# A change to a kernel

A Trainium2 kernel in Tile. Each change is traced through the code before it is run; then its result is given, and at the end why.

## The inputs

From the reference program:

~~~python
D_MODEL = 1024
BATCH = 1
SEQ = 256
DEPTH = 2
N_A_LAYERS = DEPTH // 2
N_B_LAYERS = DEPTH - N_A_LAYERS
N_DENSE = (DEPTH + 1) // 2
N_MOE = DEPTH // 2
CONV_K = 31
N_HEADS = 16
HEAD_DIM = D_MODEL // N_HEADS
MOBA_BLOCK = 256
MOBA_TOPK = 3
Q_CHUNK = 32
D_FF = ((8 * D_MODEL // 3 + 255) // 256) * 256
N_EXPERTS = 8
TOP_K_EXPERTS = 2
D_FF_EXPERT = 7 * D_MODEL // 2
ALPHA = (2.0 * DEPTH) ** 0.25
BETA = (8.0 * DEPTH) ** -0.25
LN_EPS = 1e-5
NEG_INF = -1e30
ADA_INIT = 0.5
kernel_name = "yoco_conformer_moba_deepnorm_moe"
_drawn_inputs = setup_inputs
def setup_inputs(seed: int = 0) -> dict:
    key = jax.random.key(seed)
    ks = jax.random.split(key, 32)
    D = D_MODEL
    def nrm(k, shape, std):
        return jax.random.normal(k, shape, dtype=jnp.float32) * std
    return {
        "x": nrm(ks[0], (BATCH, SEQ, D), 1.0),
        "c": nrm(ks[1], (BATCH, D), 1.0),
        "ada_w": nrm(ks[2], (DEPTH, D, 6 * D), ADA_INIT * D ** -0.5),
        "ada_b": nrm(ks[3], (DEPTH, 6 * D), 0.01),
        "ln_g": 1.0 + nrm(ks[4], (DEPTH, 2, D), 0.05),
        "ln_b": nrm(ks[5], (DEPTH, 2, D), 0.01),
        "conv_in_w": nrm(ks[6], (N_A_LAYERS, D, 2 * D), D ** -0.5),
        "conv_in_b": nrm(ks[7], (N_A_LAYERS, 2 * D), 0.01),
        "conv_dw_w": nrm(ks[8], (N_A_LAYERS, CONV_K, D), CONV_K ** -0.5),
        "conv_dw_b": nrm(ks[9], (N_A_LAYERS, D), 0.01),
        "conv_norm_g": 1.0 + nrm(ks[10], (N_A_LAYERS, D), 0.05),
        "conv_norm_b": nrm(ks[11], (N_A_LAYERS, D), 0.01),
        "conv_out_w": nrm(ks[12], (N_A_LAYERS, D, D), BETA * D ** -0.5),
        "conv_out_b": nrm(ks[13], (N_A_LAYERS, D), 0.01),
        "kv_ada_w": nrm(ks[14], (D, 2 * D), ADA_INIT * D ** -0.5),
        "kv_ada_b": nrm(ks[15], (2 * D,), 0.01),
        "w_kv": nrm(ks[16], (D, 2 * D), D ** -0.5),
        "w_q": nrm(ks[17], (N_B_LAYERS, D, D), D ** -0.5),
        "w_o": nrm(ks[18], (N_B_LAYERS, D, D), BETA * D ** -0.5),
        "ffn_w13": nrm(ks[19], (N_DENSE, D, 2 * D_FF), D ** -0.5),
        "ffn_w2": nrm(ks[20], (N_DENSE, D_FF, D), BETA * D_FF ** -0.5),
        "router_w": nrm(ks[21], (N_MOE, D, N_EXPERTS), D ** -0.5),
        "router_b": nrm(ks[22], (N_MOE, N_EXPERTS), 0.01),
        "moe_w13": nrm(ks[23], (N_MOE, N_EXPERTS, D, 2 * D_FF_EXPERT), D ** -0.5),
        "moe_w2": nrm(ks[24], (N_MOE, N_EXPERTS, D_FF_EXPERT, D), BETA * D_FF_EXPERT ** -0.5),
    }
def setup_inputs(seed=0):
    import zlib
    import numpy as np
    out = dict(_drawn_inputs(seed))
    spreads = {}
    factors = {'ada_b': 3.382,
     'conv_in_b': 5.185,
     'conv_dw_b': 4.795,
     'conv_norm_g': 2.732,
     'conv_norm_b': 20.804,
     'conv_out_b': 3.24,
     'kv_ada_b': 5.922,
     'router_b': 3.058}
    for name, (base, spread) in spreads.items():
        noise = np.random.default_rng([zlib.crc32(name.encode()), seed]).standard_normal(out[name].shape)
        drawn = base * np.exp(spread * noise) if base else spread * noise
        out[name] = jnp.asarray(drawn.astype(out[name].dtype))
    for name, factor in factors.items():
        out[name] = (out[name] * factor).astype(out[name].dtype)
    return out
~~~

## The kernel

This version passes the check below. Parts that the changes do not touch are left out, as marked.

~~~python
import math
from contextlib import ExitStack
import numpy as np
import concourse.bass as bass
import concourse.tile as tile
from concourse import mybir
from concourse.masks import make_identity
from concourse._compat import with_exitstack
F32 = mybir.dt.float32
F32R = mybir.dt.float32r
I32 = mybir.dt.int32
U32 = mybir.dt.uint32
AF = mybir.ActivationFunctionType
ALU = mybir.AluOpType
AX = mybir.AxisListType
P = 128
D = 1024
KB = D // P
S = 256
NT = S // P
CK = 31
H = 16
DH = 64
FF = 2816
NE = 8
FE = 3584
CAP = 128
ALPHA = (2.0 * 2) ** 0.25
EPS = 1e-5
SLOPES = [2.0 ** (-8.0 * (h + 1) / H) for h in range(H)]
MASKED = 2.56e32
_INS = ["x", "c", "ada_w", "ada_b", "ln_g", "ln_b", "conv_in_w", "conv_in_b", "conv_dw_w", "conv_dw_b",
        "conv_norm_g", "conv_norm_b", "conv_out_w", "conv_out_b", "kv_ada_w", "kv_ada_b", "w_kv", "w_q",
        "w_o", "ffn_w13", "ffn_w2", "router_w", "router_b", "moe_w13", "moe_w2"]
PE_CONV_BLOCKS = (2, 5, 7)
@with_exitstack
def build(ctx: ExitStack, tc: tile.TileContext, a: dict, dbg: dict | None = None):
    nc = tc.nc
    cpool = ctx.enter_context(tc.tile_pool(name="cpool", bufs=1))
    wraw = ctx.enter_context(tc.tile_pool(name="wraw", bufs=6))
    wsp = ctx.enter_context(tc.tile_pool(name="wsp", bufs=3))
    act = ctx.enter_context(tc.tile_pool(name="act", bufs=1))
    tmp = ctx.enter_context(tc.tile_pool(name="tmp", bufs=2))
    small = ctx.enter_context(tc.tile_pool(name="small", bufs=2))
    psum = ctx.enter_context(tc.tile_pool(name="psum", bufs=4, space=bass.MemoryType.PSUM))
    def dump(name, ap):
        if dbg is not None and name in dbg:
            nc.sync.dma_start(dbg[name], ap)
    def mmps(name, shape=(P, 512)):
        t = psum.tile([P, 512], F32, tag="mm", name=name)
        return t
    def accps(name):
        return psum.tile([P, 512], F32, tag="acc", name=name)
    ident = cpool.tile([P, P], F32, name="ident")
    make_identity(nc, ident)
    ones = cpool.tile([P, P], F32, name="ones")
    nc.gpsimd.memset(ones[:], 1.0)
    sel = cpool.tile([P, 4, P], F32, name="sel")
    nc.gpsimd.memset(sel[:], 0.0)
    for g in range(4):
        nc.gpsimd.memset(sel[32 * g:32 * g + 1, g, :], 1.0)
    def load(src, shape, name):
        t = wraw.tile([P] + list(shape), F32, tag="raw", name=name)
        nc.sync.dma_start(t[:], src)
        return t
    def split(raw, shape, name):
        hi = wsp.tile([P] + list(shape), F32R, tag="whi", name=name + "_h")
        lo = wsp.tile([P] + list(shape), F32R, tag="wlo", name=name + "_l")
        nc.scalar.activation(hi[:], raw[:], AF.Copy)
        nc.vector.tensor_tensor(lo[:], raw[:], hi[:].bitcast(F32), op=ALU.subtract)
        return hi, lo
    def wtile(src, shape, name):
        return split(load(src, shape, name), shape, name)
    def mm3(out, l, r, start, stop):
        (lh, ll), (rh, rl) = l, r
        nc.tensor.matmul(out, lh, rh, start=start, stop=False)
        nc.tensor.matmul(out, ll, rh, start=False, stop=False)
        nc.tensor.matmul(out, lh, rl, start=False, stop=stop)
    rows = tmp.tile([112, P], F32, tag="h32", name="rows")
# ... lines 80 to 88 left out
    xtm = act.tile([P, NT, D], F32, tag="xtm", name="xtm")
    nc.scalar.dma_start(xtm[:], a["x"][0].rearrange("(t p) d -> p t d", p=P))
    dwrows = tmp.tile([124, 2, P], F32, tag="g32", name="dwrows")
    nc.gpsimd.dma_start(dwrows[:], a["conv_dw_w"][0].rearrange("j (k p) -> (j k) p", p=P)
                        .rearrange("(u r) p -> r u p", u=2))
    cols = cpool.tile([P, 112], F32, name="cols")
    ps = mmps("ps_cols")
    nc.tensor.transpose(ps[:, :112], rows[:], ident[:112, :112])
    nc.vector.tensor_copy(cols[:], ps[:, :112])
    C_IN_B, C_DW_B, C_NG, C_NB, C_LNG, C_LNB = 8, 24, 32, 40, 48, 80
    cact = cpool.tile([P, KB], F32, name="cact")
    nc.scalar.activation(cact[:], cols[:, 0:KB], AF.Silu)
    crep = cpool.tile([P, KB, 32], F32, name="crep")
    nc.vector.tensor_copy(crep[:], cact[:, :, None].to_broadcast([P, KB, 32]))
    dwT = cpool.tile([P, CK * KB], F32, name="dwT")
    ps = mmps("ps_dw")
    for u in range(2):
        nc.tensor.transpose(ps[:, u * 124:(u + 1) * 124], dwrows[:, u, :], ident[:124, :124])
    nc.vector.tensor_copy(dwT[:], ps[:, :248])
    def ada(w, b, name):
        bias = tmp.tile([P, 512], F32, tag="adab", name=name + "_b", bufs=1)
        nc.gpsimd.dma_start(bias[:], b.rearrange("(g n) -> g n", g=4)[:, None, :].to_broadcast([4, 32, 512]))
        ps = accps(name + "_ps")
        for k in range(KB):
            raw = load(w[k * P:(k + 1) * P, :], [2048], f"{name}_w{k}")
            for g in range(4):
                nc.tensor.matmul(ps[32 * g:32 * g + 32, :], crep[:, k, :], raw[:, g * 512:(g + 1) * 512],
                                 start=(k == 0), stop=(k == KB - 1))
        e = small.tile([P, 512], F32, tag="adae", name=name + "_e", bufs=2)
        nc.vector.tensor_tensor(e[:], ps[:], bias[:], op=ALU.add)
        return e
    def ada_cols(e, name):
        c = small.tile([P, 16], F32, tag="adac", name=name + "_c", bufs=6)
        ps = mmps(name + "_tr")
        for m in range(4):
            nc.tensor.transpose(ps[:, m * P:(m + 1) * P], e[:, m * P:(m + 1) * P], ident[:])
        nc.vector.tensor_copy(c[:].rearrange("p (g m) -> p g m", g=4),
                              ps[:].rearrange("p (m g r) -> p g m r", m=4, g=4)[:, :, :, 0])
        return c
    def gate_row(e, half, name):
        r = act.tile([P, D], F32, tag="grow", name=name, bufs=1)
        for n in range(2):
            ps = mmps(f"{name}_ps{n}")
            nc.tensor.matmul(ps[:], sel[:, 2 * half + n, :], e[:], start=True, stop=True)
            nc.scalar.activation(r[:, n * 512:(n + 1) * 512], ps[:], AF.Copy, bias=1.0)
        return r
    def row_bcast(src, name, tag="row", bufs=1):
        r = act.tile([P, D], F32, tag=tag, name=name, bufs=bufs)
        nc.gpsimd.dma_start(r[:], src[None, :].to_broadcast([P, D]))
        return r
    def affine(sc, sh, ln, name):
        A = small.tile([P, KB], F32, tag="affA", name=name + "_A", bufs=4)
        B = small.tile([P, KB], F32, tag="affB", name=name + "_B", bufs=4)
        if ln is None:
            nc.vector.tensor_scalar(A[:], sc, 1.0, None, op0=ALU.add)
            nc.vector.tensor_copy(B[:], sh)
        else:
            g = cols[:, C_LNG + 8 * ln:C_LNG + 8 * ln + 8]
            b = cols[:, C_LNB + 8 * ln:C_LNB + 8 * ln + 8]
            nc.vector.scalar_tensor_tensor(A[:], sc, 1.0, g, op0=ALU.add, op1=ALU.mult)
            nc.vector.scalar_tensor_tensor(B[:], sc, 1.0, b, op0=ALU.add, op1=ALU.mult)
            nc.vector.tensor_tensor(B[:], B[:], sh, op=ALU.add)
        return A, B
    def pair8(name, tag, shape=(KB, S)):
        n = {"ab": 2, "cd": 4}[tag]
        return [act.tile([P] + list(shape), F32R, tag=tag, name=f"{name}_{u}", bufs=n) for u in "hl"]
    def to_hT(src, affs, name, want32=False):
        outs = []
        for i in range(len(affs)):
            outs.append(pair8(f"{name}{i}", "cd" if i else "ab"))
        for q in range(KB // 2):
            ps = mmps(f"{name}_tr{q}")
            for j in range(2):
                for t in range(NT):
                    k = 2 * q + j
                    nc.tensor.transpose(ps[:, j * S + t * P:j * S + (t + 1) * P],
                                        src[:, t, k * P:(k + 1) * P], ident[:])
            for (A, B), (hh, hl) in zip(affs, outs):
                h32 = tmp.tile([P, 2, S], F32, tag="h32", name=f"{name}_f{q}")
                for j in range(2):
                    k = 2 * q + j
                    nc.vector.tensor_scalar(h32[:, j, :], ps[:, j * S:(j + 1) * S], A[:, k:k + 1], B[:, k:k + 1],
                                            op0=ALU.mult, op1=ALU.add)
                nc.scalar.activation(hh[:, 2 * q:2 * q + 2, :], h32[:], AF.Copy)
                nc.vector.tensor_tensor(hl[:, 2 * q:2 * q + 2, :], h32[:], hh[:, 2 * q:2 * q + 2, :].bitcast(F32),
                                        op=ALU.subtract)
        return outs
    def rstd_of(var, name, n=1):
        if n == 1:
            w = small.tile([P, 3, n], F32, tag="lnw", name=name + "_w", bufs=4)
        else:
            w = tmp.tile([P, 3, n], F32, tag="gm", name=name + "_w")
        v, t, r = w[:, 0], w[:, 1], w[:, 2]
        nc.vector.tensor_scalar(v, var, EPS, None, op0=ALU.add)
        nc.scalar.activation(t, v, AF.Sqrt)
        nc.vector.reciprocal(r, t)
        nc.vector.tensor_tensor(t, r, r, op=ALU.mult)
        nc.vector.tensor_tensor(t, t, v, op=ALU.mult)
        nc.vector.tensor_scalar(t, t, -0.5, 1.5, op0=ALU.mult, op1=ALU.add)
        nc.vector.tensor_tensor(r, r, t, op=ALU.mult)
        return r
    def post_ln(acc, G, XB, name):
        xhat = XB if acc is None else act.tile([P, NT, D], F32, tag="big0", name=name)
        for t in range(NT):
            st = small.tile([P, 2, 6], F32, tag="bnst", name=f"{name}_st{t}")
            for n in range(2):
                sl = slice(n * 512, (n + 1) * 512)
                if acc is not None:
                    nc.vector.tensor_tensor(xhat[:, t, sl], acc[t][n][:], G[:, sl], op=ALU.mult)
                    nc.vector.tensor_tensor(xhat[:, t, sl], xhat[:, t, sl], XB[:, t, sl], op=ALU.add)
                nc.vector.bn_stats(st[:, n, :], xhat[:, t, sl])
            mv = small.tile([P, 2], F32, tag="bnmv", name=f"{name}_mv{t}")
            nc.vector.bn_aggr(mv[:], st[:])
            r = rstd_of(mv[:, 1:2], f"{name}_{t}")
            nc.vector.tensor_scalar(xhat[:, t, :], xhat[:, t, :], mv[:, 0:1], r, op0=ALU.subtract, op1=ALU.mult)
        return xhat
    def next_xb(xhat, ln, name):
        l, i = divmod(ln, 2)
        xb = act.tile([P, NT, D], F32, tag="xtm", name=name)
        g = row_bcast(a["ln_g"][l, i], f"{name}_g")
        gb = g[:, None, :].to_broadcast([P, NT, D])
        nc.vector.scalar_tensor_tensor(xb[:], xhat[:], ALPHA, gb, op0=ALU.mult, op1=ALU.mult)
        b = row_bcast(a["ln_b"][l, i], f"{name}_b")
        bb = b[:, None, :].to_broadcast([P, NT, D])
        nc.vector.scalar_tensor_tensor(xb[:], bb, ALPHA, xb[:], op0=ALU.mult, op1=ALU.add)
        return xb
    def proj_tm(hT, w, name):
        acc = [[accps(f"{name}_a{t}{n}") for n in range(2)] for t in range(NT)]
        for q in range(KB // 2):
            wh, wl = wtile(w[2 * q * P:(2 * q + 2) * P, :].rearrange("(k p) n -> p k n", p=P), [2, D],
                           f"{name}_w{q}")
            for j in range(2):
                k = 2 * q + j
                for t in range(NT):
                    ts = slice(t * P, (t + 1) * P)
                    for n in range(2):
                        ns = slice(n * 512, (n + 1) * 512)
                        mm3(acc[t][n][:], (hT[0][:, k, ts], hT[1][:, k, ts]), (wh[:, j, ns], wl[:, j, ns]),
                            k == 0, k == KB - 1)
        return acc
    def colchunk(w, c0, width, name):
        r = []
        for q in range(2):
            r.append(wtile(w[q * 512:(q + 1) * 512, c0:c0 + width].rearrange("(k p) n -> p k n", p=P),
                           [4, width], f"{name}{q}"))
        return r
    def dmajor(out, wt, f0, hT):
        for k in range(KB):
            wh, wl = wt[k // 4]
            fs = slice(f0, f0 + P)
            mm3(out, (wh[:, k % 4, fs], wl[:, k % 4, fs]), (hT[0][:, k, :], hT[1][:, k, :]), k == 0, k == KB - 1)
    aw, ab = a["ada_w"], a["ada_b"]
    def ada_group(l, g, name):
        return ada(aw[l, :, g * 2048:(g + 1) * 2048], ab[l, g * 2048:(g + 1) * 2048], name)
    e00 = ada_group(0, 0, "e00")
    c00 = ada_cols(e00, "c00")
    aff = affine(c00[:, 8:16], c00[:, 0:8], None, "aff0")
    (hT,) = to_hT(xtm, [aff], "h0")
    U = act.tile([P, KB, S + CK - 1], F32, tag="big0", name="U")
    nc.gpsimd.memset(U[:, :, 0:CK - 1], 0.0)
    dw = act.tile([P, KB, S], F32, tag="cd", name="dw", bufs=4)
    win = a["conv_in_w"][0]
    def conv_block(i):
        if i in PE_CONV_BLOCKS:
            dgs = [act.tile([P, 16, P], F32, tag="cd", name=f"dg{i}_{u}", bufs=4) for u in range(2)]
            for j in range(CK):
                nc.gpsimd.tensor_scalar(dgs[j // 16][:, j % 16, :], ident[:], dwT[:, j * KB + i:j * KB + i + 1], None, op0=ALU.mult)
            ps = accps(f"cv{i}")
            for j in range(CK):
                nc.tensor.matmul(ps[:, :S], dgs[j // 16][:, j % 16, :], U[:, i, j:j + S], start=(j == 0), stop=(j == CK - 1))
            nc.scalar.activation(dw[:, i, :], ps[:, :S], AF.Identity, bias=cols[:, C_DW_B + i:C_DW_B + i + 1])
        else:
            nc.vector.tensor_scalar(dw[:, i, :], U[:, i, 0:S], dwT[:, i:i + 1], cols[:, C_DW_B + i:C_DW_B + i + 1],
                                    op0=ALU.mult, op1=ALU.add)
            for j in range(1, CK):
                nc.vector.scalar_tensor_tensor(dw[:, i, :], U[:, i, j:j + S], dwT[:, j * KB + i:j * KB + i + 1],
                                               dw[:, i, :], op0=ALU.mult, op1=ALU.add)
    for ch in range(2):
        wa = colchunk(win, ch * 512, 512, f"cia{ch}")
        wg = colchunk(win, D + ch * 512, 512, f"cig{ch}")
        for j in range(4):
            i = ch * 4 + j
            ps = mmps(f"ci{i}")
            dmajor(ps[:, 0:S], wa, j * P, hT)
            dmajor(ps[:, S:2 * S], wg, j * P, hT)
            sg = tmp.tile([P, S], F32, tag="h32", name=f"sg{i}")
            nc.scalar.activation(sg[:], ps[:, S:2 * S], AF.Sigmoid,
                                 bias=cols[:, C_IN_B + 8 + i:C_IN_B + 9 + i])
            nc.vector.scalar_tensor_tensor(U[:, i, CK - 1:], ps[:, 0:S], cols[:, C_IN_B + i:C_IN_B + i + 1], sg[:],
                                           op0=ALU.add, op1=ALU.mult)
        for j in range(4):
            conv_block(ch * 4 + j)
    dump("U", U[:, :, CK - 1:])
    dump("dw", dw[:])
    e01 = ada_group(0, 1, "e01")
    G01 = gate_row(e01, 0, "G01")
    c01 = ada_cols(e01, "c01")
    inv = cpool.tile([P, P], F32, name="inv")
    nc.gpsimd.memset(inv[:], 1.0 / D)
    psm = mmps("cn_mean")
    for k in range(KB):
        nc.tensor.matmul(psm[:, :S], inv[:], dw[:, k, :], start=(k == 0), stop=(k == KB - 1))
    sq = act.tile([P, KB, S], F32, tag="cd", name="sq", bufs=4)
    psv = mmps("cn_var")
    for k in range(KB):
        nc.vector.tensor_tensor(dw[:, k, :], dw[:, k, :], psm[:, :S], op=ALU.subtract)
        nc.scalar.activation(sq[:, k, :], dw[:, k, :], AF.Square)
        nc.tensor.matmul(psv[:, :S], inv[:], sq[:, k, :], start=(k == 0), stop=(k == KB - 1))
    rc = rstd_of(psv[:, :S], "cn", n=S)
    zh, zl = pair8("z", "ab")
    for k in range(KB):
        nc.vector.tensor_tensor(dw[:, k, :], dw[:, k, :], rc, op=ALU.mult)
        z32 = tmp.tile([P, S], F32, tag="h32", name=f"z{k}")
        nc.scalar.activation(z32[:], dw[:, k, :], AF.Silu, scale=cols[:, C_NG + k:C_NG + k + 1],
                             bias=cols[:, C_NB + k:C_NB + k + 1])
        nc.vector.tensor_copy(zh[:, k, :], z32[:])
        nc.vector.tensor_tensor(zl[:, k, :], z32[:], zh[:, k, :].bitcast(F32), op=ALU.subtract)
    bout = row_bcast(a["conv_out_b"][0], "bout")
    nc.vector.tensor_tensor(bout[:], bout[:], G01[:], op=ALU.mult)
    nc.vector.scalar_tensor_tensor(xtm[:], xtm[:], ALPHA, bout[:, None, :].to_broadcast([P, NT, D]),
                                   op0=ALU.mult, op1=ALU.add)
    acc = proj_tm((zh, zl), a["conv_out_w"][0], "cout")
    xh0 = post_ln(acc, G01, xtm, "xh0")
    dump("xh0", xh0[:])
    e02 = ada_group(0, 2, "e02")
    c02 = ada_cols(e02, "c02")
    G02 = gate_row(e02, 1, "G02")
    (hT,) = to_hT(xh0, [affine(c02[:, 0:8], c01[:, 8:16], 0, "aff1")], "h1")
    xb = next_xb(xh0, 0, "xb1")
    w13, w2 = a["ffn_w13"][0], a["ffn_w2"][0]
    acc = [[accps(f"ff_a{t}{n}") for n in range(2)] for t in range(NT)]
    def ffn_up(c0, width):
        wa = colchunk(w13, c0, width, f"fa{c0}")
        wb = colchunk(w13, FF + c0, width, f"fb{c0}")
        nb = width // P
        gt = act.tile([P, 2, nb, S], F32R, tag="cd", name=f"gt{c0}", bufs=4)
        gh, gl = gt[:, 0], gt[:, 1]
        for q in range(nb // 2):
            pa, pb = mmps(f"pa{c0}_{q}"), mmps(f"pb{c0}_{q}")
            for j in range(2):
                dmajor(pa[:, j * S:(j + 1) * S], wa, (2 * q + j) * P, hT)
            for j in range(2):
                dmajor(pb[:, j * S:(j + 1) * S], wb, (2 * q + j) * P, hT)
            s = tmp.tile([P, 512], F32, tag="h32", name=f"s{c0}_{q}")
            g = tmp.tile([P, 512], F32, tag="g32", name=f"g{c0}_{q}")
            nc.scalar.activation(s[:], pa[:], AF.Silu)
            nc.vector.tensor_tensor(g[:], s[:], pb[:], op=ALU.mult)
            ghq = gh[:, 2 * q:2 * q + 2, :].rearrange("p k s -> p (k s)")
            glq = gl[:, 2 * q:2 * q + 2, :].rearrange("p k s -> p (k s)")
            nc.scalar.activation(ghq, g[:], AF.Copy)
            nc.vector.tensor_tensor(glq, g[:], ghq.bitcast(F32), op=ALU.subtract)
        return c0, nb, gh, gl
    def ffn_down(c0, nb, gh, gl):
        for q in range(nb // 2):
            r0 = c0 + 2 * q * P
            wh, wl = wtile(w2[r0:r0 + 2 * P, :].rearrange("(k p) n -> p k n", p=P), [2, D], f"f2_{r0}")
            for j in range(2):
                fb = 2 * q + j
                for t in range(NT):
                    ts = slice(t * P, (t + 1) * P)
                    for n in range(2):
                        ns = slice(n * 512, (n + 1) * 512)
                        mm3(acc[t][n][:], (gh[:, fb, ts], gl[:, fb, ts]), (wh[:, j, ns], wl[:, j, ns]),
                            r0 + j * P == 0, r0 + j * P == FF - P)
    pend = None
    for c0 in range(0, FF, 512):
        nxt = ffn_up(c0, min(512, FF - c0))
        if pend is not None:
            ffn_down(*pend)
        pend = nxt
    ffn_down(*pend)
    xh1 = post_ln(acc, G02, xb, "xh1")
    dump("xh1", xh1[:])
    ekv = ada(a["kv_ada_w"], a["kv_ada_b"], "ekv")
    ckv = ada_cols(ekv, "ckv")
    e10 = ada_group(1, 0, "e10")
    c10 = ada_cols(e10, "c10")
    hkv, hq = to_hT(xh1, [affine(ckv[:, 8:16], ckv[:, 0:8], 1, "affkv"),
                          affine(c10[:, 8:16], c10[:, 0:8], 1, "affq")], "h2")
    xb = next_xb(xh1, 1, "xb2")
    e11 = ada_group(1, 1, "e11")
    G11 = gate_row(e11, 0, "G11")
    c11 = ada_cols(e11, "c11")
    qT = act.tile([P, KB, S], F32, tag="big0", name="qT")
    kT = act.tile([P, KB, S], F32, tag="cd", name="kT", bufs=4)
    V = act.tile([P, NT, D], F32, tag="cd", name="V", bufs=4)
    wkv, wq, wo = a["w_kv"], a["w_q"][0], a["w_o"][0]
    for ch in range(2):
        for w, hh, dst, sc in ((wq, hq, qT, DH ** -0.5), (wkv, hkv, kT, 1.0)):
            wt = colchunk(w, ch * 512, 512, f"qk{ch}{'q' if dst is qT else 'k'}")
            for q in range(2):
                ps = mmps(f"qkps{ch}{q}")
                for j in range(2):
                    dmajor(ps[:, j * S:(j + 1) * S], wt, (2 * q + j) * P, hh)
                b0 = ch * 4 + 2 * q
                nc.scalar.activation(dst[:, b0:b0 + 2, :].rearrange("p k s -> p (k s)"), ps[:], AF.Copy, scale=sc)
    acc = proj_tm(hkv, wkv[:, D:2 * D], "vproj")
    for t in range(NT):
        for n in range(2):
            nc.scalar.activation(V[:, t, n * 512:(n + 1) * 512], acc[t][n][:], AF.Copy)
    SP = [(0, P), (P, P + S)]
    dist = act.tile([P, P + S], F32, tag="dist", name="dist")
    for t in range(NT):
        ds = dist[:, SP[t][0]:SP[t][1]]
        w = SP[t][1] - SP[t][0]
        nc.gpsimd.iota(ds, pattern=[[-1, w]], base=t * P, channel_multiplier=1, allow_small_or_imprecise_dtypes=True)
        nc.gpsimd.affine_select(out=ds, in_=ds, pattern=[[-1, w]], compare_op=ALU.is_ge, fill=MASKED,
                                base=t * P, channel_multiplier=1)
    oh, ol = pair8("o", "ab")
    for hb in range(KB):
        sc = act.tile([P, 2, P + S], F32, tag="cd", name=f"sc{hb}", bufs=4)
        mx = small.tile([P, NT, 2], F32, tag="mx", name=f"mx{hb}")
        sm = small.tile([P, NT, 2], F32, tag="sm", name=f"sm{hb}")
# ... lines 402 to 409 left out
        for t, (c0, c1) in enumerate(SP):
# ... lines 411 to 416 left out
        PT = tmp.tile([P, 2, S + P], F32, tag="gm", name=f"PT{hb}")
        psT = [mmps(f"psT{hb}_{u}") for u in range(2)]
        for t, (c0, c1) in enumerate(SP):
# ... lines 420 to 424 left out
        for u in range(2):
            nc.scalar.activation(PT[:, u, :], psT[u][:, :S + P], AF.Copy)
            us = slice(u * DH, (u + 1) * DH)
            vs = slice((2 * hb + u) * DH, (2 * hb + u + 1) * DH)
            nc.tensor.matmul(pso[us, 0:S], V[:, 0, vs], PT[:, u, 0:S], start=True, stop=False)
            nc.tensor.matmul(pso[us, P:S], V[:, 1, vs], PT[:, u, S:S + P], start=False, stop=True)
        nc.scalar.activation(oh[:, hb, :], pso[:, :S], AF.Copy)
        nc.vector.tensor_tensor(ol[:, hb, :], pso[:, :S], oh[:, hb, :].bitcast(F32), op=ALU.subtract)
    acc = proj_tm((oh, ol), wo, "wo")
    xh2 = post_ln(acc, G11, xb, "xh2")
    dump("xh2", xh2[:])
    e12 = ada_group(1, 2, "e12")
    c12 = ada_cols(e12, "c12")
    G12 = gate_row(e12, 1, "G12")
    A, B = affine(c12[:, 0:8], c11[:, 8:16], 2, "aff3")
    rw = act.tile([P, KB, NE], F32, tag="rw", name="rw")
    nc.gpsimd.dma_start(rw[:], a["router_w"][0].rearrange("(k p) e -> p k e", p=P))
    rb = act.tile([P, NE], F32, tag="rb", name="rb")
    nc.gpsimd.dma_start(rb[:], a["router_b"][0][None, :].to_broadcast([P, NE]))
    psl = accps("logits")
    for q in range(KB // 2):
        ps = mmps(f"r_tr{q}")
# ... lines 447 to 450 left out
        h32 = tmp.tile([P, 2, S], F32, tag="h32", name=f"r_f{q}")
# ... lines 452 to 462 left out
    lg = small.tile([P, NT, NE], F32, tag="lg", name="lg", bufs=1)
# ... lines 464 to 466 left out
    top = small.tile([P, NT, 8], F32, tag="top", name="top", bufs=1)
    tix = small.tile([P, NT, 8], U32, tag="tix", name="tix", bufs=1)
# ... lines 469 to 471 left out
    tif = small.tile([P, NT, 8], F32, tag="tif", name="tif", bufs=1)
    nc.vector.tensor_copy(tif[:], tix[:])
    w01 = small.tile([P, 2, NT], F32, tag="w01", name="w01", bufs=1)
# ... lines 475 to 479 left out
    ioe = small.tile([P, CAP], F32, tag="ioe", name="ioe", bufs=1)
    nc.gpsimd.iota(ioe[:], pattern=[[1, CAP]], base=0, channel_multiplier=0, allow_small_or_imprecise_dtypes=True)
    M = small.tile([P, NT, NE], F32, tag="M", name="M", bufs=1)
    gates = small.tile([P, NT, NE], F32, tag="gates", name="gates", bufs=1)
    m1 = small.tile([P, NT, NE], F32, tag="m1", name="m1", bufs=1)
# ... lines 485 to 492 left out
    tri = cpool.tile([P, P], F32, name="tri")
# ... lines 494 to 502 left out
    pos = small.tile([P, NT, NE], F32, tag="pos", name="pos", bufs=1)
    nc.vector.tensor_scalar(m1[:], M[:], -4096.0, 4096.0, op0=ALU.mult, op1=ALU.add)
    nc.vector.tensor_tensor(pos[:], m1[:], psp[:, 0:2 * NE].rearrange("p (t e) -> p t e", t=NT), op=ALU.add)
    pos2 = small.tile([P, NT, NE], F32, tag="pos2", name="pos2", bufs=1)
    nc.vector.tensor_scalar(pos2[:], pos[:], -float(CAP), None, op0=ALU.add)
    cmax = small.tile([P, 1], F32, tag="cmax", name="cmax", bufs=1)
    nc.vector.tensor_reduce(cmax[:], psn[:, 0:NE], axis=AX.X, op=ALU.max)
    cmi = small.tile([P, 1], I32, tag="cmi", name="cmi", bufs=1)
    nc.vector.tensor_copy(cmi[:], cmax[:])
    def gather(e0, n, posx, name):
        oneh = tmp.tile([P, NT, n, CAP], F32R, tag="oneh", name=name + "_P", bufs=1)
# ... lines 514 to 517 left out
        outs = []
        for i in range(n):
            xe = act.tile([P, 2, KB, CAP], F32R, tag="cd", name=f"{name}_x{i}", bufs=4)
            outs.append([xe[:, 0], xe[:, 1], None])
        for k in range(KB):
# ... lines 523 to 528 left out
            x32 = tmp.tile([P, n, CAP], F32, tag="h32", name=f"{name}_f{k}")
# ... lines 530 to 535 left out
        for i in range(n):
# ... lines 537 to 539 left out
            pt = act.tile([P, S], F32R, tag="pt", name=f"{name}_pt{i}", bufs=3)
# ... lines 541 to 543 left out
    def exp_up(e, j, xe):
        w = a["moe_w13"][0, e]
        wa = colchunk(w, j * 512, 512, f"ea{e}_{j}_")
        pa = mmps(f"epa{e}_{j}")
# ... lines 548 to 550 left out
        wb = colchunk(w, FE + j * 512, 512, f"eb{e}_{j}_")
        pb = mmps(f"epb{e}_{j}")
# ... lines 553 to 555 left out
        s = tmp.tile([P, 512], F32, tag="h32", name=f"es{e}_{j}")
        g = tmp.tile([P, 512], F32, tag="g32", name=f"eg{e}_{j}")
# ... lines 558 to 562 left out
        gt = tmp.tile([P, 2, 4, CAP], F32R, tag="gm", name=f"egt{e}_{j}")
        gh, gl = gt[:, 0], gt[:, 1]
# ... lines 565 to 568 left out
    oacc = {}
    def exp_down(e, j, gh, gl):
        if j == 0:
            oacc[e] = [accps(f"eo{e}_{n}") for n in range(2)]
# ... lines 573 to 583 left out
    def combine(e, pt):
        o = oacc.pop(e)
        for n in range(2):
            ns = slice(n * 512, (n + 1) * 512)
            og = tmp.tile([P, 512], F32, tag="h32", name=f"og{e}_{n}")
            nc.vector.tensor_tensor(og[:], o[n][:], G12[:, ns], op=ALU.mult)
            gm = tmp.tile([P, 2, 512], F32R, tag="gm", name=f"om{e}_{n}")
# ... lines 591 to 599 left out
        pend, xes = None, {}
# ... lines 601 to 624 left out
def kernel(**inputs):
# ... lines 626 to 632 left out
    for name in _INS:
        v = _np.ascontiguousarray(inputs[name])
        arrays[f"in_{name}_dram"] = v
        args[name] = nc.dram_tensor(f"in_{name}_dram", v.shape, _mybir.dt.from_np(v.dtype), kind="ExternalInput").ap()
    args["out"] = nc.dram_tensor("out_0_dram", (1, S, D), F32, kind="ExternalOutput").ap()
# ... lines 638 to 642 left out
~~~

## The check

Each version is built for the chip and then run in the instruction-level simulator with its race detector on. The run must end, and the outputs must be finite and agree with the reference within bounds. A version can fail by a data race, a semaphore race, a deadlock, NaN or inf, wrong values, a read of memory that it has not written, or a refusal by the build. The simulator fills memory that was never written with NaN and refuses most reads of bytes that still belong to an earlier tile. Tile gives a tile its slot at its first write; tiles of one tag take their slots in the order in which the code first writes them, while other ready work may be reordered; a deadlock over slots is found when the kernel is built.

## Change 1, to the kernel above

~~~diff
--- before.py
+++ after.py
@@ -32,7 +32,7 @@
 _INS = ["x", "c", "ada_w", "ada_b", "ln_g", "ln_b", "conv_in_w", "conv_in_b", "conv_dw_w", "conv_dw_b",
         "conv_norm_g", "conv_norm_b", "conv_out_w", "conv_out_b", "kv_ada_w", "kv_ada_b", "w_kv", "w_q",
         "w_o", "ffn_w13", "ffn_w2", "router_w", "router_b", "moe_w13", "moe_w2"]
-PE_CONV_BLOCKS = (2, 5, 7)
+PE_CONV_BLOCKS = (5, 6, 7)
 @with_exitstack
 def build(ctx: ExitStack, tc: tile.TileContext, a: dict, dbg: dict | None = None):
     nc = tc.nc
@@ -46,11 +46,12 @@
     def dump(name, ap):
         if dbg is not None and name in dbg:
             nc.sync.dma_start(dbg[name], ap)
-    def mmps(name, shape=(P, 512)):
-        t = psum.tile([P, 512], F32, tag="mm", name=name)
-        return t
+    def mmps(name):
+        return psum.tile([P, 512], F32, tag="mm", name=name, bufs=3)
     def accps(name):
         return psum.tile([P, 512], F32, tag="acc", name=name)
+    def sideps(name):
+        return psum.tile([P, 512], F32, tag="side", name=name, bufs=1)
     ident = cpool.tile([P, P], F32, name="ident")
     make_identity(nc, ident)
     ones = cpool.tile([P, P], F32, name="ones")
@@ -105,18 +106,24 @@
     for u in range(2):
         nc.tensor.transpose(ps[:, u * 124:(u + 1) * 124], dwrows[:, u, :], ident[:124, :124])
     nc.vector.tensor_copy(dwT[:], ps[:, :248])
-    def ada(w, b, name):
-        bias = tmp.tile([P, 512], F32, tag="adab", name=name + "_b", bufs=1)
-        nc.gpsimd.dma_start(bias[:], b.rearrange("(g n) -> g n", g=4)[:, None, :].to_broadcast([4, 32, 512]))
-        ps = accps(name + "_ps")
-        for k in range(KB):
-            raw = load(w[k * P:(k + 1) * P, :], [2048], f"{name}_w{k}")
-            for g in range(4):
-                nc.tensor.matmul(ps[32 * g:32 * g + 32, :], crep[:, k, :], raw[:, g * 512:(g + 1) * 512],
-                                 start=(k == 0), stop=(k == KB - 1))
-        e = small.tile([P, 512], F32, tag="adae", name=name + "_e", bufs=2)
-        nc.vector.tensor_tensor(e[:], ps[:], bias[:], op=ALU.add)
-        return e
+    class Ada:
+        def __init__(self, w, b, name):
+            self.w, self.name, self.k = w, name, 0
+            self.bias = tmp.tile([P, 512], F32, tag="adab", name=name + "_b", bufs=1)
+            nc.gpsimd.dma_start(self.bias[:], b.rearrange("(g n) -> g n", g=4)[:, None, :].to_broadcast([4, 32, 512]))
+            self.ps = sideps(name + "_ps")
+        def step(self, n=KB):
+            for k in range(self.k, min(KB, self.k + n)):
+                raw = load(self.w[k * P:(k + 1) * P, :], [2048], f"{self.name}_w{k}")
+                for g in range(4):
+                    nc.tensor.matmul(self.ps[32 * g:32 * g + 32, :], crep[:, k, :], raw[:, g * 512:(g + 1) * 512],
+                                     start=(k == 0), stop=(k == KB - 1))
+            self.k = min(KB, self.k + n)
+        def done(self):
+            self.step()
+            e = small.tile([P, 512], F32, tag="adae", name=self.name + "_e", bufs=2)
+            nc.vector.tensor_tensor(e[:], self.ps[:], self.bias[:], op=ALU.add)
+            return e
     def ada_cols(e, name):
         c = small.tile([P, 16], F32, tag="adac", name=name + "_c", bufs=6)
         ps = mmps(name + "_tr")
@@ -156,22 +163,22 @@
         outs = []
         for i in range(len(affs)):
             outs.append(pair8(f"{name}{i}", "cd" if i else "ab"))
-        for q in range(KB // 2):
-            ps = mmps(f"{name}_tr{q}")
-            for j in range(2):
-                for t in range(NT):
-                    k = 2 * q + j
-                    nc.tensor.transpose(ps[:, j * S + t * P:j * S + (t + 1) * P],
-                                        src[:, t, k * P:(k + 1) * P], ident[:])
-            for (A, B), (hh, hl) in zip(affs, outs):
-                h32 = tmp.tile([P, 2, S], F32, tag="h32", name=f"{name}_f{q}")
+        for t in range(NT):
+            ts = slice(t * P, (t + 1) * P)
+            for q in range(KB // 2):
+                ps = mmps(f"{name}_tr{t}{q}")
                 for j in range(2):
                     k = 2 * q + j
-                    nc.vector.tensor_scalar(h32[:, j, :], ps[:, j * S:(j + 1) * S], A[:, k:k + 1], B[:, k:k + 1],
-                                            op0=ALU.mult, op1=ALU.add)
-                nc.scalar.activation(hh[:, 2 * q:2 * q + 2, :], h32[:], AF.Copy)
-                nc.vector.tensor_tensor(hl[:, 2 * q:2 * q + 2, :], h32[:], hh[:, 2 * q:2 * q + 2, :].bitcast(F32),
-                                        op=ALU.subtract)
+                    nc.tensor.transpose(ps[:, j * P:(j + 1) * P], src[:, t, k * P:(k + 1) * P], ident[:])
+                for (A, B), (hh, hl) in zip(affs, outs):
+                    h32 = tmp.tile([P, 2, P], F32, tag="h32", name=f"{name}_f{t}{q}")
+                    for j in range(2):
+                        k = 2 * q + j
+                        nc.vector.tensor_scalar(h32[:, j, :], ps[:, j * P:(j + 1) * P], A[:, k:k + 1], B[:, k:k + 1],
+                                                op0=ALU.mult, op1=ALU.add)
+                    ks = slice(2 * q, 2 * q + 2)
+                    nc.scalar.activation(hh[:, ks, ts], h32[:], AF.Copy)
+                    nc.vector.tensor_tensor(hl[:, ks, ts], h32[:], hh[:, ks, ts].bitcast(F32), op=ALU.subtract)
         return outs
     def rstd_of(var, name, n=1):
         if n == 1:
@@ -180,12 +187,16 @@
             w = tmp.tile([P, 3, n], F32, tag="gm", name=name + "_w")
         v, t, r = w[:, 0], w[:, 1], w[:, 2]
         nc.vector.tensor_scalar(v, var, EPS, None, op0=ALU.add)
-        nc.scalar.activation(t, v, AF.Sqrt)
-        nc.vector.reciprocal(r, t)
-        nc.vector.tensor_tensor(t, r, r, op=ALU.mult)
-        nc.vector.tensor_tensor(t, t, v, op=ALU.mult)
-        nc.vector.tensor_scalar(t, t, -0.5, 1.5, op0=ALU.mult, op1=ALU.add)
-        nc.vector.tensor_tensor(r, r, t, op=ALU.mult)
+        nc.vector.tensor_scalar(t.bitcast(I32), v.bitcast(I32), 1, None, op0=ALU.arith_shift_right)
+        nc.vector.tensor_scalar(r.bitcast(I32), t.bitcast(I32), -1, 0x5F3759DF, op0=ALU.mult, op1=ALU.add)
+        nc.vector.tensor_scalar(v, v, -0.5, None, op0=ALU.mult)
+        for _ in range(3):
+            if n == 1:
+                nc.vector.scalar_tensor_tensor(t, r, v, r, op0=ALU.mult, op1=ALU.mult)
+            else:
+                nc.vector.tensor_tensor(t, r, r, op=ALU.mult)
+                nc.vector.tensor_tensor(t, t, v, op=ALU.mult)
+            nc.vector.scalar_tensor_tensor(r, t, 1.5, r, op0=ALU.add, op1=ALU.mult)
         return r
     def post_ln(acc, G, XB, name):
         xhat = XB if acc is None else act.tile([P, NT, D], F32, tag="big0", name=name)
@@ -212,19 +223,23 @@
         bb = b[:, None, :].to_broadcast([P, NT, D])
         nc.vector.scalar_tensor_tensor(xb[:], bb, ALPHA, xb[:], op0=ALU.mult, op1=ALU.add)
         return xb
+    def rows_tm(acc, g, tiles, nrows):
+        for t in range(NT):
+            ts = slice(t * P, (t + 1) * P)
+            for r0, b0, (wh, wl) in tiles:
+                for j in range(2):
+                    for n in range(2):
+                        ns = slice(n * 512, (n + 1) * 512)
+                        gh, gl = b0[0][:, b0[2] + j, ts], b0[1][:, b0[2] + j, ts]
+                        mm3(acc[t][n][:], (gh, gl), (wh[:, j, ns], wl[:, j, ns]), r0 + j * P == 0,
+                            r0 + j * P == nrows - P)
+    def row_tile(w, r0, name):
+        return wtile(w[r0:r0 + 2 * P, :].rearrange("(k p) n -> p k n", p=P), [2, D], f"{name}{r0}")
     def proj_tm(hT, w, name):
         acc = [[accps(f"{name}_a{t}{n}") for n in range(2)] for t in range(NT)]
-        for q in range(KB // 2):
-            wh, wl = wtile(w[2 * q * P:(2 * q + 2) * P, :].rearrange("(k p) n -> p k n", p=P), [2, D],
-                           f"{name}_w{q}")
-            for j in range(2):
-                k = 2 * q + j
-                for t in range(NT):
-                    ts = slice(t * P, (t + 1) * P)
-                    for n in range(2):
-                        ns = slice(n * 512, (n + 1) * 512)
-                        mm3(acc[t][n][:], (hT[0][:, k, ts], hT[1][:, k, ts]), (wh[:, j, ns], wl[:, j, ns]),
-                            k == 0, k == KB - 1)
+        tiles = [(q * 2 * P, (hT[0], hT[1], 2 * q), row_tile(w, q * 2 * P, name)) for q in range(KB // 2)]
+        for part in (tiles[:1], tiles[1:2], tiles[2:]):
+            rows_tm(acc, None, part, D)
         return acc
     def colchunk(w, c0, width, name):
         r = []
@@ -239,8 +254,8 @@
             mm3(out, (wh[:, k % 4, fs], wl[:, k % 4, fs]), (hT[0][:, k, :], hT[1][:, k, :]), k == 0, k == KB - 1)
     aw, ab = a["ada_w"], a["ada_b"]
     def ada_group(l, g, name):
-        return ada(aw[l, :, g * 2048:(g + 1) * 2048], ab[l, g * 2048:(g + 1) * 2048], name)
-    e00 = ada_group(0, 0, "e00")
+        return Ada(aw[l, :, g * 2048:(g + 1) * 2048], ab[l, g * 2048:(g + 1) * 2048], name)
+    e00 = ada_group(0, 0, "e00").done()
     c00 = ada_cols(e00, "c00")
     aff = affine(c00[:, 8:16], c00[:, 0:8], None, "aff0")
     (hT,) = to_hT(xtm, [aff], "h0")
@@ -276,43 +291,51 @@
                                  bias=cols[:, C_IN_B + 8 + i:C_IN_B + 9 + i])
             nc.vector.scalar_tensor_tensor(U[:, i, CK - 1:], ps[:, 0:S], cols[:, C_IN_B + i:C_IN_B + i + 1], sg[:],
                                            op0=ALU.add, op1=ALU.mult)
-        for j in range(4):
-            conv_block(ch * 4 + j)
+    e01 = ada_group(0, 1, "e01").done()
+    G01 = gate_row(e01, 0, "G01")
+    c01 = ada_cols(e01, "c01")
+    for i in range(KB):
+        conv_block(i)
     dump("U", U[:, :, CK - 1:])
     dump("dw", dw[:])
-    e01 = ada_group(0, 1, "e01")
-    G01 = gate_row(e01, 0, "G01")
-    c01 = ada_cols(e01, "c01")
     inv = cpool.tile([P, P], F32, name="inv")
     nc.gpsimd.memset(inv[:], 1.0 / D)
+    NS = 4
     psm = mmps("cn_mean")
+    for k in range(NS):
+        nc.tensor.matmul(psm[:, :S], inv[:], dw[:, k, :], start=(k == 0), stop=(k == NS - 1))
+    cs = tmp.tile([P, 3, S], F32, tag="gm", name="cn_s")
+    nc.vector.tensor_scalar(cs[:, 0, :], psm[:, :S], float(D) / (NS * P), None, op0=ALU.mult)
+    psm, psv = accps("cn_m"), accps("cn_v")
     for k in range(KB):
+        nc.vector.tensor_tensor(dw[:, k, :], dw[:, k, :], cs[:, 0, :], op=ALU.subtract)
+        sq = tmp.tile([P, S], F32, tag="h32", name=f"sq{k}")
+        nc.scalar.activation(sq[:], dw[:, k, :], AF.Square)
         nc.tensor.matmul(psm[:, :S], inv[:], dw[:, k, :], start=(k == 0), stop=(k == KB - 1))
-    sq = act.tile([P, KB, S], F32, tag="cd", name="sq", bufs=4)
-    psv = mmps("cn_var")
-    for k in range(KB):
-        nc.vector.tensor_tensor(dw[:, k, :], dw[:, k, :], psm[:, :S], op=ALU.subtract)
-        nc.scalar.activation(sq[:, k, :], dw[:, k, :], AF.Square)
-        nc.tensor.matmul(psv[:, :S], inv[:], sq[:, k, :], start=(k == 0), stop=(k == KB - 1))
-    rc = rstd_of(psv[:, :S], "cn", n=S)
+        nc.tensor.matmul(psv[:, :S], inv[:], sq[:], start=(k == 0), stop=(k == KB - 1))
+    nc.vector.tensor_copy(cs[:, 1, :], psm[:, :S])
+    nc.vector.tensor_tensor(cs[:, 2, :], cs[:, 1, :], cs[:, 1, :], op=ALU.mult)
+    nc.vector.tensor_tensor(cs[:, 2, :], psv[:, :S], cs[:, 2, :], op=ALU.subtract)
+    rc = rstd_of(cs[:, 2, :], "cn", n=S)
     zh, zl = pair8("z", "ab")
     for k in range(KB):
+        nc.vector.tensor_tensor(dw[:, k, :], dw[:, k, :], cs[:, 1, :], op=ALU.subtract)
         nc.vector.tensor_tensor(dw[:, k, :], dw[:, k, :], rc, op=ALU.mult)
         z32 = tmp.tile([P, S], F32, tag="h32", name=f"z{k}")
         nc.scalar.activation(z32[:], dw[:, k, :], AF.Silu, scale=cols[:, C_NG + k:C_NG + k + 1],
                              bias=cols[:, C_NB + k:C_NB + k + 1])
-        nc.vector.tensor_copy(zh[:, k, :], z32[:])
+        nc.scalar.activation(zh[:, k, :], z32[:], AF.Copy)
         nc.vector.tensor_tensor(zl[:, k, :], z32[:], zh[:, k, :].bitcast(F32), op=ALU.subtract)
     bout = row_bcast(a["conv_out_b"][0], "bout")
     nc.vector.tensor_tensor(bout[:], bout[:], G01[:], op=ALU.mult)
     nc.vector.scalar_tensor_tensor(xtm[:], xtm[:], ALPHA, bout[:, None, :].to_broadcast([P, NT, D]),
                                    op0=ALU.mult, op1=ALU.add)
     acc = proj_tm((zh, zl), a["conv_out_w"][0], "cout")
+    e02 = ada_group(0, 2, "e02").done()
+    c02 = ada_cols(e02, "c02")
+    G02 = gate_row(e02, 1, "G02")
     xh0 = post_ln(acc, G01, xtm, "xh0")
     dump("xh0", xh0[:])
-    e02 = ada_group(0, 2, "e02")
-    c02 = ada_cols(e02, "c02")
-    G02 = gate_row(e02, 1, "G02")
     (hT,) = to_hT(xh0, [affine(c02[:, 0:8], c01[:, 8:16], 0, "aff1")], "h1")
     xb = next_xb(xh0, 0, "xb1")
     w13, w2 = a["ffn_w13"][0], a["ffn_w2"][0]
@@ -324,51 +347,49 @@
         gt = act.tile([P, 2, nb, S], F32R, tag="cd", name=f"gt{c0}", bufs=4)
         gh, gl = gt[:, 0], gt[:, 1]
         for q in range(nb // 2):
-            pa, pb = mmps(f"pa{c0}_{q}"), mmps(f"pb{c0}_{q}")
+            g = tmp.tile([P, 2, S], F32, tag="g32", name=f"g{c0}_{q}")
             for j in range(2):
-                dmajor(pa[:, j * S:(j + 1) * S], wa, (2 * q + j) * P, hT)
-            for j in range(2):
-                dmajor(pb[:, j * S:(j + 1) * S], wb, (2 * q + j) * P, hT)
-            s = tmp.tile([P, 512], F32, tag="h32", name=f"s{c0}_{q}")
-            g = tmp.tile([P, 512], F32, tag="g32", name=f"g{c0}_{q}")
-            nc.scalar.activation(s[:], pa[:], AF.Silu)
-            nc.vector.tensor_tensor(g[:], s[:], pb[:], op=ALU.mult)
-            ghq = gh[:, 2 * q:2 * q + 2, :].rearrange("p k s -> p (k s)")
-            glq = gl[:, 2 * q:2 * q + 2, :].rearrange("p k s -> p (k s)")
-            nc.scalar.activation(ghq, g[:], AF.Copy)
-            nc.vector.tensor_tensor(glq, g[:], ghq.bitcast(F32), op=ALU.subtract)
-        return c0, nb, gh, gl
-    def ffn_down(c0, nb, gh, gl):
-        for q in range(nb // 2):
-            r0 = c0 + 2 * q * P
-            wh, wl = wtile(w2[r0:r0 + 2 * P, :].rearrange("(k p) n -> p k n", p=P), [2, D], f"f2_{r0}")
-            for j in range(2):
-                fb = 2 * q + j
-                for t in range(NT):
-                    ts = slice(t * P, (t + 1) * P)
-                    for n in range(2):
-                        ns = slice(n * 512, (n + 1) * 512)
-                        mm3(acc[t][n][:], (gh[:, fb, ts], gl[:, fb, ts]), (wh[:, j, ns], wl[:, j, ns]),
-                            r0 + j * P == 0, r0 + j * P == FF - P)
-    pend = None
-    for c0 in range(0, FF, 512):
+                ps = mmps(f"up{c0}_{q}{j}")
+                dmajor(ps[:, 0:S], wa, (2 * q + j) * P, hT)
+                dmajor(ps[:, S:2 * S], wb, (2 * q + j) * P, hT)
+                s = tmp.tile([P, S], F32, tag="h32", name=f"s{c0}_{q}{j}")
+                nc.scalar.activation(s[:], ps[:, 0:S], AF.Silu)
+                nc.vector.tensor_tensor(g[:, j, :], s[:], ps[:, S:2 * S], op=ALU.mult)
+            nc.scalar.activation(gh[:, 2 * q:2 * q + 2, :], g[:], AF.Copy)
+            nc.vector.tensor_tensor(gl[:, 2 * q:2 * q + 2, :], g[:], gh[:, 2 * q:2 * q + 2, :].bitcast(F32),
+                                    op=ALU.subtract)
+        return [(c0 + 2 * q * P, (gh, gl, 2 * q)) for q in range(nb // 2)]
+    def ffn_down(parts):
+        rows_tm(acc, None, [(r0, b0, row_tile(w2, r0, "f2_")) for r0, b0 in parts], FF)
+    bgs = [Ada(a["kv_ada_w"], a["kv_ada_b"], "ekv"), None]
+    pend = []
+    for i, c0 in enumerate(range(0, FF, 512)):
         nxt = ffn_up(c0, min(512, FF - c0))
-        if pend is not None:
-            ffn_down(*pend)
-        pend = nxt
-    ffn_down(*pend)
+        if i in (1, 2):
+            bgs[0].step(4)
+        if i == 2:
+            ekv = bgs[0].done()
+            ckv = ada_cols(ekv, "ckv")
+            bgs[1] = ada_group(1, 0, "e10")
+        if i in (3, 4):
+            bgs[1].step(4)
+        if i == 4:
+            e10 = bgs[1].done()
+            c10 = ada_cols(e10, "c10")
+        while len(pend) > 1:
+            ffn_down([pend.pop(0)])
+        pend += nxt
+    while len(pend) > 2:
+        ffn_down([pend.pop(0)])
+    ffn_down(pend)
+    e11 = ada_group(1, 1, "e11").done()
+    G11 = gate_row(e11, 0, "G11")
+    c11 = ada_cols(e11, "c11")
     xh1 = post_ln(acc, G02, xb, "xh1")
     dump("xh1", xh1[:])
-    ekv = ada(a["kv_ada_w"], a["kv_ada_b"], "ekv")
-    ckv = ada_cols(ekv, "ckv")
-    e10 = ada_group(1, 0, "e10")
-    c10 = ada_cols(e10, "c10")
     hkv, hq = to_hT(xh1, [affine(ckv[:, 8:16], ckv[:, 0:8], 1, "affkv"),
                           affine(c10[:, 8:16], c10[:, 0:8], 1, "affq")], "h2")
     xb = next_xb(xh1, 1, "xb2")
-    e11 = ada_group(1, 1, "e11")
-    G11 = gate_row(e11, 0, "G11")
-    c11 = ada_cols(e11, "c11")
     qT = act.tile([P, KB, S], F32, tag="big0", name="qT")
     kT = act.tile([P, KB, S], F32, tag="cd", name="kT", bufs=4)
     V = act.tile([P, NT, D], F32, tag="cd", name="V", bufs=4)
@@ -383,6 +404,8 @@
                 b0 = ch * 4 + 2 * q
                 nc.scalar.activation(dst[:, b0:b0 + 2, :].rearrange("p k s -> p (k s)"), ps[:], AF.Copy, scale=sc)
     acc = proj_tm(hkv, wkv[:, D:2 * D], "vproj")
+    e12 = ada_group(1, 2, "e12").done()
+    c12 = ada_cols(e12, "c12")
     for t in range(NT):
         for n in range(2):
             nc.scalar.activation(V[:, t, n * 512:(n + 1) * 512], acc[t][n][:], AF.Copy)
@@ -433,8 +456,6 @@
     acc = proj_tm((oh, ol), wo, "wo")
     xh2 = post_ln(acc, G11, xb, "xh2")
     dump("xh2", xh2[:])
-    e12 = ada_group(1, 2, "e12")
-    c12 = ada_cols(e12, "c12")
     G12 = gate_row(e12, 1, "G12")
     A, B = affine(c12[:, 0:8], c11[:, 8:16], 2, "aff3")
     rw = act.tile([P, KB, NE], F32, tag="rw", name="rw")
~~~

### Trace

**1. Hunks in order.**
- `PE_CONV_BLOCKS` goes from (2,5,7) to (5,6,7).
- `mmps` drops from 4 PSUM buffers (pool default) to `bufs=3`. `accps` keeps 4 and a new tag `side` has 1.
- `ada` becomes class `Ada`, accumulating in `side`, with `step` and `done`.
- `to_hT` loops by `t`, then `q`.
- `rstd_of` replaces Sqrt and reciprocal by an integer seed and three Newton steps.
- `rows_tm` and `row_tile` are new, and `proj_tm` makes four row tiles before multiplying.
- The conv section delays all `conv_block` calls until both `ch` trips and e01 are written. The statistics use a shift in `cs` and the accumulators `cn_m` and `cn_v`.
- e02/G02 move before `post_ln` xh0. The FFN loop is rebuilt with single `up` banks and interleaved `Ada` steps. e11/G11 move before `post_ln` xh1, and e12/c12 move up to the V projection.

**2. PSUM total.** mm 3 + acc 4 + side 1 = 8 banks, and each tile is 512 fp32 = 2 KiB. The Trainium skill's PSUM page gives 8 banks of 2 KiB per partition, so the space fits exactly.

**3. Do three mm banks still serve the unaltered conv-in loop?** The lines are `wa = colchunk(win, ch * 512, 512, ...)` and `wg = colchunk(win, D + ch * 512, 512, ...)`. Each `colchunk` runs `for q in range(2)` and makes two `wtile`s, so one trip of `ch` writes four `whi` tiles: wa[0], wa[1], wg[0], wg[1]. `wsp` has `bufs=3`, unchanged. wa[0], wa[1] and wg[0] take the three slots. The first write of wg[1], `nc.scalar.activation(hi[:], raw[:], AF.Copy)`, therefore needs one of those three released. The `wlo` tag counts the same way.

Readers, from `wh, wl = wt[k // 4]`: each `dmajor` reads index 0 for k=0..3 and index 1 for k=4..7. The j loop calls both
`dmajor(ps[:, 0:S], wa, j * P, hT)` and `dmajor(ps[:, S:2 * S], wg, j * P, hT)` for j=0..3. The last readers of wa[0] and wa[1] are thus in j=3, and the last reader of wg[0] is there too.

**4. By hand, ch=0, before the change.** mm had four banks.
- j=0: ci0 takes a bank. The wa half runs and the wg half reaches k=3, then needs wg[1].
- j=1, 2, 3: ci1, ci2, ci3 take the other three banks. Their wa halves depend only on wa[0], wa[1], hT and a bank, so they are ready work that may be moved ahead.
- After ci3's wa half, wa[0] has no reader left. Its slot goes to wg[1], and all four wg halves finish.

The passing version needs all four mm banks at once here.

**5. By hand, ch=0, after the change.** mm has three banks.
- ci0, ci1 and ci2 take them. Their wa halves can run.
- ci3's first write is the wa half at k=0, with `start` true. It needs one of the three mm banks released.
- ci0's bank is released only after its readers: `nc.scalar.activation(sg[:], ps[:, S:2 * S], AF.Sigmoid, ...)` and the `scalar_tensor_tensor` into `U`. Both need the wg half of ci0 finished, k=4..7 included, hence wg[1].
- wg[1] needs a `whi` slot. wa[0] and wa[1] are still to be read by ci3's wa half, and wg[0] by ci3's wg half.

The cycle is: ci3 bank → ci0 evacuated → wg[1] written → wa[0] released → ci3 wa half → ci3 bank. ci1 and ci2 stand as ci0 does.

**6. Can reordering or another holder break the cycle?** Tags are first written in code order, so wg[1] cannot precede wg[0] and ci3 cannot precede ci0. Even a free choice among ready work leaves no runnable instruction that releases a `whi` slot, because every one of the three resident tiles has a reader in ci3. Earlier mm tiles (`ps_cols`, `ps_dw`, c00's transpose, the h0 transposes) have readers that do not depend on this loop, so they all free; three remains the most ci0..ci3 can have. The new `side` bank cannot stand in, being another tag. The cycle holds on every schedule.

**7. The FFN as well.** `ffn_up` now makes `ps = mmps(f"up{c0}_{q}{j}")` for q,j in 2×2. Each bank holds a wa half and a wb half, with wa and wb again four tiles in three slots. up00, up01, up10 wait on wb[1], and up11 cannot get a bank. Earlier, `pa` held wa for two j, so the third bank (pa of q=1) finished wa. The same cycle arises, later.

**8. `proj_tm` with four tiles in three slots.** Tile 3's split waits for tile 0. `rows_tm(acc, None, part, D)` with `tiles[:1]` reads only tile 0 for both t, so it completes and frees that slot. The last part starts at r0=512, and stop falls at 768+128 = 896 = D−P. No cycle here.

**9. G02 before xh0, with `grow` at one buffer.** G02's writes wait for G01's last reader in `post_ln`. Those instructions are all on the Vector engine now that Sqrt is gone, and none reads G02. The two gate banks held meanwhile leave one mm bank, which `post_ln` does not use. G11 against G02 behaves alike.

**10. Numerics.** The shift is on raw bits. `-1 * t + 0x5F3759DF` goes through fp32, where the Vector page says integers are exact only below 2^24. A loss of some 64 units in a value near 10^9 is a seed error near 2^-17, which three Newton steps remove. `cs` scaling: sum/1024 × 1024/512 is the mean of four blocks, and the variance is E[sq] − m² of the shifted data, consistent.

**11. FFN order.** pend lengths after the trips are 2, 3, 3, 3, 3, 2. The last call has r0=2304 and 2560, with stop at 2688 = FF−P. At most three `gt` are live in four `cd` slots. Conv: dw plus dg5 pair plus dg6_0 fills `cd`, and dg6_1 waits for block 5's matmuls, which can run.

**12. Weighing.** Steps 8 to 11 close. Step 5 is certain on every schedule and is found while the build places slots, before any value is computed; step 7 repeats it. `exp_up` is partly left out and is not needed. The forecast is a slot deadlock, met first at ci3 of the first `ch` trip.

Verdict before the run: it deadlocks (chance of passing: 4 in 100).

### Result

The version deadlocked.

~~~text
DeadlockException: Deadlock detected!
Tile xb1_g_1559 (needed by I-1560, InstDMACopy from kernel.py::144) is waiting for a slot of tag 'row' of pool 'act' (bufs=1); all of that tag's slots are held by bout_1249.
Tile cig01_h_267 (needed by I-269, InstActivation from kernel.py::70) is waiting for a slot of tag 'whi' of pool 'wsp' (bufs=3); all of that tag's slots are held by cia00_h_249, cia01_h_255, cig00_h_261.
Tile ci3_427 (needed by I-428, InstMatmult from kernel.py::77) is waiting for a slot of tag 'mm' of pool 'psum' (bufs=3); all of that tag's slots are held by ci0_271, ci1_323, ci2_375.
Tile ekv_b_1569 (needed by I-1570, InstDMACopy from kernel.py::113) is waiting for a slot of tag 'adab' of pool 'tmp' (bufs=1); all of that tag's slots are held by e02_b_1377.
Tile cout256_1263 (needed by I-1264, InstDMACopy from kernel.py::65) is waiting for a slot of tag 'raw' of pool 'wraw' (bufs=6); all of that tag's slots are held by cia10_479, cia11_485, cig01_265, cig10_491, cig11_497, cout0_1257.
If the tiles on a line above must be live at the same time, raise bufs= for their tag or give some of them another tag.
  line 659, in kernel: with _tile.TileContext(nc) as tc:
~~~

## Trying a fix

Steps 3 to 5 found the fault: `cig01_h_267` waits for `whi`, held by `cia00_h_249`, `cia01_h_255` and `cig00_h_261`, while `ci3_427` waits for `mm`, held by `ci0_271`, `ci1_323` and `ci2_375`. Step 7 found the same cycle in `ffn_up`; both need repair.

~~~diff
--- before.py
+++ after.py
@@ -284,5 +284,5 @@
         for j in range(4):
             i = ch * 4 + j
-            ps = mmps(f"ci{i}")
+            ps = accps(f"ci{i}")
             dmajor(ps[:, 0:S], wa, j * P, hT)
             dmajor(ps[:, S:2 * S], wg, j * P, hT)
@@ -349,11 +349,13 @@
         for q in range(nb // 2):
             g = tmp.tile([P, 2, S], F32, tag="g32", name=f"g{c0}_{q}")
+            pa, pb = mmps(f"pa{c0}_{q}"), mmps(f"pb{c0}_{q}")
             for j in range(2):
-                ps = mmps(f"up{c0}_{q}{j}")
-                dmajor(ps[:, 0:S], wa, (2 * q + j) * P, hT)
-                dmajor(ps[:, S:2 * S], wb, (2 * q + j) * P, hT)
+                dmajor(pa[:, j * S:(j + 1) * S], wa, (2 * q + j) * P, hT)
+            for j in range(2):
+                dmajor(pb[:, j * S:(j + 1) * S], wb, (2 * q + j) * P, hT)
+            for j in range(2):
                 s = tmp.tile([P, S], F32, tag="h32", name=f"s{c0}_{q}{j}")
-                nc.scalar.activation(s[:], ps[:, 0:S], AF.Silu)
-                nc.vector.tensor_tensor(g[:, j, :], s[:], ps[:, S:2 * S], op=ALU.mult)
+                nc.scalar.activation(s[:], pa[:, j * S:(j + 1) * S], AF.Silu)
+                nc.vector.tensor_tensor(g[:, j, :], s[:], pb[:, j * S:(j + 1) * S], op=ALU.mult)
             nc.scalar.activation(gh[:, 2 * q:2 * q + 2, :], g[:], AF.Copy)
             nc.vector.tensor_tensor(gl[:, 2 * q:2 * q + 2, :], g[:], gh[:, 2 * q:2 * q + 2, :].bitcast(F32),
~~~

The four `acc` banks are free during conv-in, so `ci3` can finish reading `wa[0]` and release its slot. In the FFN, `pa` and `pb` of q=0 plus `pa` of q=1 fit three `mm` banks and complete `wa`. Space totals stay the same: eight PSUM banks and no new SBUF. The risks are left-out attention or router lines that need a fourth `mm` bank, and the accuracy of the integer seed. Both seem smaller than the chance of a pass. Chance of passing: 77 in 100.

The patched version passed the check.

The run confirms that the patched version builds and agrees with the reference; it was not run on a chip. The patch cures the fault. The `ci` tiles now share `acc` with the `cv` tiles, and `ffn_up` gives up the change's one bank per `j`. Both loops still rely on `wa` work moving ahead, with four `whi` tiles for three slots. Neither hunk was run alone, so the need for the second is not proven by a run.

## Why change 1 failed

The rule is the printed check's: a tile takes its slot at its first write, in code order per tag, and the build finds a deadlock over slots. It decides the case together with the slot counts of two tags. The loop's `colchunk`, `dmajor` and evacuation lines are unchanged. Before the change, the fourth `mm` bank protected them, since `ci3` could finish its `wa` half and release a weight slot.

On a chip. The build stops while the instructions are being ordered, so no program exists and nothing reaches a chip.

The trace in hindsight. The forecast was right, and step 5 decided it. Step 7's second cycle, in `ffn_up`, was not reached by a run, because the build stopped first; the patched version removes it on the same count. The patched version keeps the `rstd_of` seed, the early G02 and the four-tile `proj_tm`, so its pass bears out what steps 8 to 11 concluded, for this check's inputs.

To carry over. When a change takes a buffer from one tag, take every loop, changed or not, that holds that tag while waiting on tiles of another tag, and count both tags together. Here four `mm` banks had been making up for three `whi` slots serving four weight tiles.
